# A change to a kernel

A Trainium2 kernel in Tile. Each change is traced through the code before it is run; then its result is given, and at the end why.

## The inputs

From the reference program:

~~~python
D_MODEL = 1024
BATCH = 1
SEQ = 512
DEPTH = 1
CHUNK = 64
Q_BLOCK = 128
ROPE_THETA = 500000.0
EPS = 1e-6
NEG = -1e30
MLA_HEADS = 8
MLA_Q_LORA = 384
MLA_KV_LORA = 256
MLA_NOPE = 64
MLA_ROPE = 32
MLA_V = 64
DSA_HEADS = 8
DSA_HEAD_DIM = 64
DSA_ROT = DSA_HEAD_DIM // 4
IDX_HEADS = 8
IDX_DIM = 64
IDX_ROT = IDX_DIM // 4
DSA_TOPK_MAX = 256
N_GROUPS = 8
EXPERTS_PER_GROUP = 4
N_EXPERTS = N_GROUPS * EXPERTS_PER_GROUP
EXPERT_FF = 256
TOPK_IN_GROUP = 2
IN_SIZES = (
    MLA_Q_LORA,
    MLA_KV_LORA,
    MLA_ROPE,
    DSA_HEADS * DSA_HEAD_DIM,
    DSA_HEADS * DSA_HEAD_DIM,
    DSA_HEADS * DSA_HEAD_DIM,
    IDX_HEADS * IDX_DIM,
    IDX_DIM,
    IDX_HEADS,
    D_MODEL,
    D_MODEL,
)
IN_WIDTH = sum(IN_SIZES)
N_META = 16
CONV_WIDTH = D_MODEL
CONV_KERNEL = 31
RWKV_HEAD = 64
RWKV_HEADS = D_MODEL // RWKV_HEAD
RWKV_WIDTH = RWKV_HEADS * RWKV_HEAD
DECAY_LORA = 64
ICLR_LORA = 64
GATE_LORA = 160
D_FF = 2816
FFN_KERNEL = 3
ALPHA = (2.0 * DEPTH) ** 0.25
def setup_inputs(seed=0):
    out = dict(first_inputs(seed))
    for name, value in second_inputs(seed + 1).items():
        if name != "x":
            out[name + "_2"] = value
    return out
def setup_inputs(seed=0):
    import zlib
    import numpy as np
    out = dict(_drawn_inputs(seed))
    spreads = {}
    factors = {'mla_q_norm_g': 2.944, 'b_router_group': 2.857, 'b_router_expert': 3.609}
    for name, (base, spread) in spreads.items():
        noise = np.random.default_rng([zlib.crc32(name.encode()), seed]).standard_normal(out[name].shape)
        drawn = base * np.exp(spread * noise) if base else spread * noise
        out[name] = __import__('jax').numpy.asarray(drawn.astype(out[name].dtype))
    for name, factor in factors.items():
        out[name] = (out[name] * factor).astype(out[name].dtype)
    return out
~~~

## The kernel

This version passes the check below. Parts that the changes do not touch are left out, as marked.

~~~python
import math
from contextlib import ExitStack
import numpy as np
import concourse.bass as bass
import concourse.tile as tile
from concourse import mybir
from concourse.bass import ds
from concourse._compat import with_exitstack
F32 = mybir.dt.float32
F32R = mybir.dt.float32r
I32 = mybir.dt.int32
AF = mybir.ActivationFunctionType
OP = mybir.AluOpType
# ... lines 14 to 79 left out
def tile_blocks(ctx: ExitStack, tc: tile.TileContext, a, out, dbg=None):
    nc = tc.nc
    V, A, G, TE, SY = nc.vector, nc.scalar, nc.gpsimd, nc.tensor, nc.sync
    X = mybir.AxisListType.X
# ... lines 84 to 86 left out
    sm = front.enter_context(tc.tile_pool(name="small", bufs=1))
    block1 = ExitStack()
    ua, ut, u1 = (block1.enter_context(tc.tile_pool(name=n_, bufs=1, reuse_waits="tile"))
# ... lines 90 to 97 left out
    def U(tag, name, dt=F32, n=512):
        if tag == "H":
            return up.tile([128, 532], dt, name=name, tag=tag, bufs=NU[tag])
        p = {"T": ut, "M": ua, "D": ua, "O": ua, "P": ua}.get(tag, u1)
        return p.tile([128, 512], dt, name=name, tag=tag, bufs=NU[tag])[:, :n]
    def ps(tag, name="ps", n=512):
        return (pm if tag in ("mm", "cb") else pb if tag in ("xg", "ms") else pp).tile([128, 512], F32, name=name, tag=tag, bufs=PS[tag])[:, :n]
# ... lines 105 to 116 left out
    def C(name, rows=128):
        g, o, w = _COFF[name]
        return csts[g][:rows, o:o + w]
    load_consts(0)
    ident = C("ident")
# ... lines 122 to 134 left out
        V.tensor_tensor(l, r, h, op=OP.subtract)
# ... lines 136 to 143 left out
    def wtile1(src, kt, n):
        hs, ls = [], []
# ... lines 146 to 159 left out
        TE.matmul(o, lh, rh, start=start, stop=False)
        TE.matmul(o, lh, rl, start=False, stop=False)
        TE.matmul(o, ll, rh, start=False, stop=stop)
    def rsqrt(x, n, mul, eps):
        p = x.shape[0]
        s = sm.tile([128, 18], F32, name="rsA", bufs=2)[:p, :n]
        y = sm.tile([128, 18], F32, name="rsY", bufs=4)[:p, :n]
        t = sm.tile([128, 18], F32, name="rsT", bufs=2)[:p, :n]
        V.tensor_scalar(s, x, mul, eps, op0=OP.mult, op1=OP.add)
        V.tensor_scalar(y.bitcast(I32), s.bitcast(I32), -0.5, float(0x5f3759df), op0=OP.mult, op1=OP.add)
        for i in range(3):
            V.tensor_tensor(t, y, y, op=OP.mult)
            V.scalar_tensor_tensor(t, t, -0.5, s, op0=OP.mult, op1=OP.mult)
            V.scalar_tensor_tensor(y, t, 1.5, y, op0=OP.add, op1=OP.mult)
        return y
# ... lines 175 to 177 left out
        A.activation(y, x, AF.Sqrt, scale=mul, bias=epst[eps][:p])
# ... lines 179 to 204 left out
    (gmix, gq, gkv, gff), _ = vectors("vec1", [[(a["norm_mix_g"][0], 8), (a["mla_q_norm_g"][0], 3),
                                               (a["mla_kv_norm_g"][0], 2), (a["norm_ffn_g"][0], 8)]])
# ... lines 207 to 221 left out
            p = ps("pt")
# ... lines 223 to 249 left out
        V.tensor_tensor(t[0], x1, co, op=OP.mult)
        V.tensor_tensor(t[1], x_2, si, op=OP.mult)
        V.tensor_tensor(t[2], x_2, co, op=OP.mult)
        V.tensor_tensor(t[3], x1, si, op=OP.mult)
# ... lines 254 to 265 left out
        def body(bp, p, i=i):
# ... lines 267 to 287 left out
    for bp in range(2):
# ... lines 289 to 292 left out
        k2 = U("T", "ki2", n=256).rearrange("p (b s j) -> p b s j", b=2, s=2)
# ... lines 294 to 296 left out
        for s in range(2):
            b = 2 * bp + s
            TE.transpose(p[:, b * 128:(b + 1) * 128], k2[:, s].rearrange("p s j -> p (s j)"), ident)
    evac(kiT, p)
    for bp in range(2):
        for s in range(2):
            b = 2 * bp + s
            for ci, c0, c1, r_ in ((0, 0, 256, rq), (1, 0, 128, rq), (1, 128, 256, rk), (2, 24, 152, rk)):
                v_ = CN[ci, bp][:, s, c0:c1]
                V.tensor_scalar(v_, v_, r_[:, b:b + 1], None, op0=OP.mult)
    cq, ck = [], []
    for lst, gv, f, ci, c0 in ((cq, gq, 0, 0, 0), (cq, gq, 1, 0, 128), (cq, gq, 2, 1, 0),
                               (ck, gkv, 0, 1, 128), (ck, gkv, 1, 2, 24)):
        p = ps("tp")
        for b in range(4):
            TE.transpose(p[:, b * 128:(b + 1) * 128], CN[ci, b // 2][:, b % 2, c0:c0 + 128], ident)
        h_, l_ = U("C", "ch", F32R), U("C", "cl", F32R)
        split_t(h_, l_, p, gv[:, f:f + 1])
        lst.append((h_, l_))
    def heads_fm(c0, tag, name):
        wh, wl = load_w(w_in, c0, 256)
        tms = []
        def body(bp, p):
            d = U("T", "tm").rearrange("p (s c) -> p s c", s=2)
# ... lines 321 to 323 left out
            tms.append(d)
        proj_tm(wh, wl, body)
        res = []
        for f in range(2):
            q = ps("tp")
            for b in range(4):
                TE.transpose(q[:, b * 128:(b + 1) * 128], tms[b // 2][:, b % 2, f * 128:(f + 1) * 128], ident)
            t = U(tag, name)
            evac(t, q)
            res.append(t)
# ... lines 334 to 336 left out
    for bi in (1, 2, 3):
        nk = 128 * (bi + 1)
        sc, wk = (ua.tile([128, nk], F32, name=f"{n_}{bi}") for n_ in ("sc", "wk"))
        for h in range(8):
            if h % 2 == 0:
                pq = [ps("sps", n=nk) for _ in range(2)]
# ... lines 343 to 355 left out
        with tc.high_priority(offset=-PTK):
            for r in range(16):
                m8 = sm.tile([128, 8], F32, name="m8", bufs=2)
                V.max(m8, sc if r == 0 else wk)
                V.match_replace(wk, m8, sc if r == 0 else wk, LOW)
            V.tensor_tensor(wk, wk, sc, op=OP.is_equal)
            V.tensor_scalar(wk, wk, NEG, None, op0=OP.mult)
        sel[bi] = wk
    sel[0] = C("zmask")[:, 384:]
    def attention(bi, qf, kf, v, mask, scale, o_sb):
        nk = 128 * (bi + 1)
        po = ps("po")
        for f in range(2):
            ptbs, ss = [], [ps("sps", n=nk) for _ in range(2)]
# ... lines 370 to 372 left out
            for j in (2 * f, 2 * f + 1):
                s = ss[j % 2]
                st = sm.tile([128, 4], F32, name="st", bufs=5)
# ... lines 376 to 380 left out
                pt = ps("pt", n=nk)
                for kb in range(bi + 1):
                    TE.transpose(pt[:, kb * 128:(kb + 1) * 128], pr[:, kb * 128:(kb + 1) * 128], ident)
                ptb = U("B", "ptb", n=nk)
                evac(ptb, pt)
                ptbs.append(ptb)
# ... lines 387 to 393 left out
    wrt = u1.tile([128, 8, 40], F32, name="wrt")
    SY.dma_start(wrt[:, :, 0:8], kview(a["w_router_group"][0]))
    SY.dma_start(wrt[:, :, 8:40], kview(a["w_router_expert"][0]))
    brt = sm.tile([128, 40], F32, name="brt")
    for c0, nn, src in ((0, 8, a["b_router_group"][0]), (8, 32, a["b_router_expert"][0])):
        SY.dma_start(brt[:, c0:c0 + nn], bass.AP(tensor=src.tensor, offset=src.offset, ap=[[0, 128], [1, nn]]))
    cdr = a["conv_dw_2"][0].rearrange("j c -> (j c)")
    (ln_g, ln_b, mus, w0h, a0h, k_k, k_a, r_k, lxg, lxb, cdb, clg, clb, bgh, l1g, l1b, _, _), vec2 = vectors("vec2", [
# ... lines 402 to 409 left out
        V.tensor_scalar(v_, v_, 0.5, None, op0=OP.mult)
    mu1, k_ah, k_a1 = (cp.tile([128, n_], F32, name=f"vec3{i}") for i, n_ in enumerate((27, 8, 8)))
    V.tensor_scalar(mu1, mus, -1.0, 1.0, op0=OP.mult, op1=OP.add)
    V.tensor_scalar(k_ah, k_a, 0.5, None, op0=OP.mult)
# ... lines 414 to 416 left out
    zm = C("zmask")
    w_uq, w_uk, w_uv = a["w_uq"][0], a["w_uk"][0], a["w_uv"][0]
    def mla_proj(i):
        wh, wl = load_w(w_uq, 384 * i, 384, kt=3)
        qT, kT, va, tq = [], [], [], []
        for b in range(4):
            p = ps("mm", n=384)
# ... lines 424 to 426 left out
            t = U("T", "tq", n=384)
# ... lines 428 to 431 left out
            tq.append(t)
        for h in range(4):
            p = ps("tp")
            for b in range(4):
                TE.transpose(p[:96, b * 128:(b + 1) * 128], tq[b][:, h * 96:(h + 1) * 96], ident)
            t = U("M", "qaT")
            evac(t[:96], p[:96])
            qT.append(t)
        cs = slice(256 * i, 256 * i + 256)
        def src(k0, k1, dst):
            SY.dma_start(dst[:, :2], kview(w_uk)[:, :, cs])
            SY.dma_start(dst[:, 2:], kview(w_uv)[:, :, cs])
        wh, wl = wtile1(src, 4, 256)
        tk = []
        for bp in range(2):
            pk, pv = ps("mm"), ps("mm")
# ... lines 448 to 454 left out
            for s in range(2):
                b = 2 * bp + s
                t = U("T", "tk", n=384)
# ... lines 458 to 460 left out
                tk.append(t)
            t = U("M", "va")
            evac(t, pv)
            va.append(t)
        for h in range(4):
            p = ps("tp")
            for b in range(4):
                TE.transpose(p[:96, b * 128:(b + 1) * 128], tk[b][:, h * 96:(h + 1) * 96], ident)
            t = U("M", "kaT")
            evac(t[:96], p[:96])
            kT.append(t)
        return qT, kT, va
    def split_o(ts, tag):
        res = []
        for t in ts:
            h_, l_ = U(tag, "osh", F32R), U(tag, "osl", F32R)
            halve(t, h_, l_)
            res.append((h_, l_))
        return res
    def mla_attn(qkv):
        qT, kT, va = qkv
        o_sb = [U("O", "oa") for _ in range(2)]
        with tc.high_priority(offset=PAT):
# ... lines 484 to 487 left out
            return split_o(o_sb, "C")
    def dsa_proj(i):
# ... lines 490 to 493 left out
        def body(bp, p):
            t = U("D", "vb")
            evac(t.rearrange("p (s c) -> p s c", s=2), p)
            vb.append(t)
        proj_tm(wh, wl, body)
        return qT, kT, vb
    def dsa_attn(qkv):
        qT, kT, vb = qkv
        o_sb = [U("O", "ob") for _ in range(2)]
        with tc.high_priority(offset=PAT):
# ... lines 504 to 509 left out
    def gates(off, c, tag):
        wh, wl = load_w(w_in, off + 256 * c, 256)
        res = []
        for m in range(2):
            ms = slice(m * 128, (m + 1) * 128)
            pg = ps("mm")
            for k in range(8):
                mm3(pg, wh[k][:, ms], wl[k][:, ms], HH[k], HL[k], k == 0, k == 7)
            t = U(tag, "sg")
            A.activation(t, pg, AF.Sigmoid)
            res.append(t)
        return res
    def oproj(w, c2, osp, body):
        wh, wl = load_w(w, 512 * c2, 512, kt=4)
        for m in range(4):
            ms = slice(m * 128, (m + 1) * 128)
            py = ps("mm")
            for k in range(4):
                mm3(py, wh[k][:, ms], wl[k][:, ms], osp[k][0], osp[k][1], k == 0, k == 3)
# ... lines 529 to 540 left out
        V.tensor_tensor(YA[f], py, YA[f], op=OP.mult)
# ... lines 542 to 545 left out
    for c2 in range(2):
        gb = gates(3816, 2 * c2, "T") + gates(3816, 2 * c2 + 1, "T")
        def body(f, py):
# ... lines 549 to 551 left out
            h_, l_ = U("C", "yh", F32R), U("E", "yl", F32R)
            split_t(h_, l_, t)
            Y.append((h_, l_))
        oproj(a["w_o_b"][0], c2, osb, body)
    x2 = {}
    for b in range(4):
        for s in range(2):
            x2[b, s] = U("H", "x2")
            SY.dma_start(x2[b, s][:, :512], x[b * 128:(b + 1) * 128, s * 512:(s + 1) * 512])
    RS, PLG = [], []
    XD = tc.dram_tile([T1, D], F32, name="rows")
    s8 = sm.tile([128, 8], F32, name="ssf")
    s4 = sm.tile([128, 4], F32, name="ssfs")
    def logits(bp, c):
        if c == 0:
            PLG.append(ps(("tp", "po")[bp]))
        plg = PLG[bp]
        p = ps("pt")
        for b in range(2):
            xb = x2[2 * bp + b, c // 2][:, (c % 2) * 256:(c % 2 + 1) * 256]
            for f in range(2):
                TE.transpose(p[:, (2 * b + f) * 128:(2 * b + f + 1) * 128], xb[:, f * 128:(f + 1) * 128], ident)
# ... lines 574 to 585 left out
    warm = sm.tile([1, 1], F32, name="warm")
    for c in range(4):
# ... lines 588 to 590 left out
        for bp in range(2):
            p = ps("mm")
# ... lines 593 to 606 left out
    lg = sm.tile([128, 4, 40], F32, name="lg")
# ... lines 608 to 620 left out
    ua = ut = u1 = block1.enter_context(tc.tile_pool(name="unitsm", bufs=1, reuse_waits="tile"))
    pp = block1.enter_context(tc.tile_pool(name="psumm", bufs=1, space=PSUM, reuse_waits="tile"))
    pb = block1.enter_context(tc.tile_pool(name="psumd", bufs=1, space=PSUM, reuse_waits="tile"))
    pm = block1.enter_context(tc.tile_pool(name="psumc", bufs=1, space=PSUM, reuse_waits="tile"))
    NU.update({"A": 8, "X": 8, "O": 4, "T": 7, "Z": 4})
    PS.update({"xg": 1, "pg": 2, "py": 2, "ms": 1, "cb": 2})
# ... lines 627 to 631 left out
    w_g, w_u, w_d = a["w_gate"][0], a["w_up"][0], a["w_down"][0]
    def wexp(src, kt):
        n = 1024 // kt
        res = []
        for k0 in range(0, src.shape[1], kt):
            wctr[0] = (wctr[0] + 1) % NWE
            wp, nb = (wa, NWA) if wctr[0] < NWA else (wb, NWE - NWA)
            t = wp.tile([128, 1024], F32, name="we", bufs=nb).rearrange("p (k c) -> p k c", k=kt)
            SY.dma_start(t, src[:, k0:k0 + kt])
            res += [t[:, k] for k in range(kt)]
        return res
    def load_pair(pr_):
        e = 2 * pr_
        def rows4(w):
            return w.rearrange("(s p k) c -> s p k c", s=2, p=128)
        return ([[sum((wexp(rows4(w[e + s])[i], 4) for i in range(2)), []) for s in range(2)] for w in (w_g, w_u)]
                + [[wexp(kview(w_d[e + s]), 1) for s in range(2)]])
    def bcast_row(src, t):
        SY.dma_start(t, bass.AP(tensor=src.tensor, offset=src.offset, ap=[[0, 128], [1, 512]]))
    TB = u1.tile([128, 4, 68], F32R, name="tab")
    V.tensor_copy(TB[:, :, 0::3][:, :, :2], C("tok")[:, :, None].to_broadcast([128, 4, 2]))
    halve(rs4[:, :, None], TB[:, :, 1:2], TB[:, :, 2:3])
    gperm = u1.tile([128, 2, 4], F32, name="gperm")
    SY.dma_start(gperm, a["norm_ffn_g"][0].rearrange("(s p k) -> p s k", s=2, p=128))
# ... lines 656 to 661 left out
    def first_max(v, n, down, name):
        m = st(name + "m", 1)
        V.reduce_max(m, v, axis=X)
        o = st(name + "o", n)
        V.tensor_tensor(o, v, m.to_broadcast([128, 4, n]), op=OP.is_equal)
        V.tensor_tensor(o, o, C(down)[:, None, :].to_broadcast([128, 4, n]), op=OP.mult)
        k = st(name + "k", 1)
        V.reduce_max(k, o, axis=X)
        V.tensor_tensor(o, o, k.to_broadcast([128, 4, n]), op=OP.is_equal)
# ... lines 671 to 680 left out
    V.scalar_tensor_tensor(ig2, o1, LOW, ig, op0=OP.mult, op1=OP.add)
# ... lines 682 to 688 left out
    V.tensor_tensor(d4, o1, o2, op=OP.add)
# ... lines 690 to 693 left out
    ppos = ps("ms")
    f2 = "p b e -> p (b e)"
    TE.matmul(ppos[:, :128], C("tri"), Sl.rearrange(f2), start=True, stop=False)
# ... lines 697 to 701 left out
    cmax = sm.tile([128, 1], F32, name="cmax")
    V.reduce_max(cmax, ppos[:, 128:160], axis=X)
    cnt = sm.tile([128, 1], I32, name="cnt")
    V.tensor_copy(cnt, cmax)
    slot = C("slot")
    def onehots(qd):
        oh = []
        for bp in range(2):
            t = U("T" if qd else "Z", "oh", F32R).rearrange("p (s e j) -> p s e j", s=2, e=4)
            for s in range(2):
                b = 2 * bp + s
                V.tensor_tensor(t[:, s], slot[:, None, :].to_broadcast([128, 4, 64]),
                                pos[:, b, 4 * qd:4 * qd + 4, None].to_broadcast([128, 4, 64]), op=OP.is_equal)
                oh.append(t[:, s].rearrange("p e j -> p (e j)"))
        return oh
    oh0 = onehots(0)
    ex = st("ex", 8)
    V.tensor_tensor(ex, gl, gm.to_broadcast([128, 4, 8]), op=OP.subtract)
    A.activation(ex, ex, AF.Exp)
    sg_ = st("sgr", 1)
    V.reduce_sum(sg_, ex, axis=X)
    V.reciprocal(sg_, sg_)
    w1, w2, e2 = st("w1", 1), st("w2", 1), st("e2x", 1)
    V.tensor_tensor(e2, m2, m1, op=OP.subtract)
    A.activation(e2, e2, AF.Exp)
    V.tensor_scalar(w1, e2, 1.0, None, op0=OP.add)
    V.reciprocal(w1, w1)
    V.tensor_tensor(w2, w1, e2, op=OP.mult)
    V.tensor_tensor(w1, w1, sg_, op=OP.mult)
    V.tensor_tensor(w2, w2, sg_, op=OP.mult)
    c4 = st("c4", 4)
    V.tensor_tensor(c4, o1, w1.to_broadcast([128, 4, 4]), op=OP.mult)
    V.tensor_tensor(d4, o2, w2.to_broadcast([128, 4, 4]), op=OP.mult)
    V.tensor_tensor(c4, c4, d4, op=OP.add)
    spread(Cw, c4)
    if dbg:
        dbg("Cw", Cw)
    halve(Cw, TB[:, :, 4:36], TB[:, :, 36:68])
    A.activation(warm, ex[:1, 0, :1], AF.Silu)
    def gather(pr_, oh):
        pt = ps("ms", n=68)
# ... lines 743 to 762 stand in the diff
            xs = xr[:, 512 * s:512 * s + 512].rearrange("p (f k) -> p k f", k=4)
            for k in range(4):
                TE.transpose(p[:, k], xs[:, k], ident)
# ... lines 766 to 773 stand in the diff
            for k in range(8):
                for s in range(2):
                    TE.matmul(pg[s * 64:(s + 1) * 64, c0:c0 + 256], XG[k][:, s * 64:(s + 1) * 64],
                              w[s][k], start=(k == 0), stop=(k == 7))
        hd = U("T", "hd")
        A.activation(hd[:, :256], pg[:, :256], AF.Silu, scale=cw[:, 0:1])
        V.scalar_tensor_tensor(hd[:, 256:], pg[:, 256:], cw[:, 1:2], hd[:, :256], op0=OP.mult, op1=OP.mult)
        p = ps("ms")
        for f in range(2):
            TE.transpose(p[:, f * 128:(f + 1) * 128], hd[:, 256 + f * 128:256 + (f + 1) * 128], ident)
        hT = U("T", "hT", n=256)
        evac(hT, p[:, :256])
        yp = []
        for hf in range(2):
            py = ps("py")
            for f in range(2):
                for s in range(2):
                    TE.matmul(py[s * 64:(s + 1) * 64], hT[:, f * 128 + s * 64:f * 128 + (s + 1) * 64],
                              wd[s][f][:, hf * 512:(hf + 1) * 512], start=(f == 0), stop=(f == 1))
# ... lines 793 to 800 stand in the diff
            t = U(tags[i], "wo")
            if src.shape[2] == 256:
                SY.dma_start(t.rearrange("p (k c) -> p k c", k=2), src[:, 2 * i:2 * i + 2])
            else:
                SY.dma_start(t, src[:, i // 2, (i % 2) * 512:(i % 2 + 1) * 512])
            res.append(t)
        return res
    nmax = nc.values_load(cnt[0:1, 0:1], min_val=0, max_val=T1)
    with tc.If(nmax > _CAP):
# ... lines 810 to 820 stand in the diff
            for bp in range(2):
                V.tensor_copy(pe_[:, 2 * bp:2 * bp + 2, 2:3], RS[bp][:, :, None])
            for r in range(4):
                oh = U("T", "fo").rearrange("p (b j) -> p b j", b=4)
                sh = sm.tile([128, 8], F32, name="sh", bufs=1)
                for b in range(4):
                    for hf in range(2):
                        V.tensor_scalar(sh[:, 2 * b + hf:2 * b + hf + 1], pe_[:, b, 0:1],
                                        float(BIG + _CAP + 128 * r + 64 * hf), None, op0=OP.subtract)
                        V.tensor_scalar(oh[:, b, hf * 64:(hf + 1) * 64], C("slot64"), sh[:, 2 * b + hf:2 * b + hf + 1],
                                        None, op0=OP.is_equal)
                pg = ps("pg")
                for k in range(8):
                    p = ps("cb", n=128)
                    fs = slice((k % 4) * 128, (k % 4 + 1) * 128)
                    for b in range(4):
                        TE.matmul(p, xp[b, k // 4][:, fs], oh[:, b], start=(b == 0), stop=(b == 3))
                    xg = U("T", "fx", n=128)
                    V.tensor_scalar(xg, p, gff[:, k:k + 1], None, op0=OP.mult)
                    TE.matmul(pg[:, 0:256], xg, wg[k // 2][:, k % 2 * 256:k % 2 * 256 + 256], start=(k == 0), stop=(k == 7), skip_group_check=True)
                    TE.matmul(pg[:, 256:512], xg, wu[k // 2][:, k % 2 * 256:k % 2 * 256 + 256], start=False, stop=(k == 7), skip_group_check=True)
                pc = ps("ms")
                for b in range(4):
                    TE.matmul(pc[:, 0:3], oh[:, b], pe_[:, b], start=(b == 0), stop=(b == 3))
                cw = sm.tile([128, 2], F32, name="fcw", bufs=1)
                V.tensor_copy(cw, pc[:, 1:3])
                V.tensor_tensor(cw[:, 0:1], cw[:, 0:1], cw[:, 1:2], op=OP.mult)
                hd = U("T", "fh")
                A.activation(hd[:, :256], pg[:, :256], AF.Silu, scale=cw[:, 1:2])
                V.scalar_tensor_tensor(hd[:, 256:], pg[:, 256:], cw[:, 0:1], hd[:, :256], op0=OP.mult, op1=OP.mult)
                p = ps("cb")
                for f in range(2):
                    TE.transpose(p[:, f * 128:(f + 1) * 128], hd[:, 256 + f * 128:256 + (f + 1) * 128], ident)
                hT = U("T", "ft", n=256)
                V.tensor_copy(hT, p[:, :256])
                p = ps("cb")
                for b in range(4):
                    TE.transpose(p[:, b * 128:(b + 1) * 128], oh[:, b], ident)
                oT = U("T", "fot")
                V.tensor_copy(oT, p)
                for hf in range(2):
                    py = ps("py")
                    for f in range(2):
                        TE.matmul(py, hT[:, f * 128:(f + 1) * 128], wd[2 * f + hf],
                                  start=(f == 0), stop=(f == 1))
                    yb = U("T", "fy")
                    V.tensor_copy(yb, py)
                    for b in range(4):
# ... lines 869 to 893 stand in the diff
                for hf in range(2):
                    p = ps("cb")
                    for i, (oht, yp) in enumerate(YP):
                        TE.matmul(p, oht[:, bs], yp[hf][0], start=(i == 0), stop=False)
                        TE.matmul(p, oht[:, bs], yp[hf][1], start=False, stop=(i == 1))
                    V.tensor_tensor(xv[b, hf], p, xv[b, hf], op=OP.add)
    gfin = [U("X", "gfin") for _ in range(2)]
    for s in range(2):
        bcast_row(a["final_norm_g"][s * 512:(s + 1) * 512], gfin[s])
    N2 = 528
    TY = 12
    xl, HH, HL = [], [], []
    def entry_stats(b):
        xl.append([U("A", "xl") for _ in range(2)])
        sx, s2, sv = (sm.tile([128, 2], F32, name=n_, bufs=2) for n_ in ("sx", "s2", "sv"))
        mn, rn = sm.tile([128, 1], F32, name="mn", bufs=2), sm.tile([128, 2], F32, name="rn", bufs=2)
        for s in range(2):
            A.activation(U("T", "junk"), xv[b, s], AF.Square, accum_out=s2[:, s:s + 1])
            V.tensor_tensor_reduce(xl[b][s], xv[b, s], gfin[s], 1.0, 0.0, OP.mult, OP.add, sx[:, s:s + 1])
        V.tensor_tensor(mn, sx[:, 0:1], sx[:, 1:2], op=OP.add)
        V.tensor_scalar(mn, mn, -1.0 / D, None, op0=OP.mult)
        for s in range(2):
            A.activation(U("T", "junk"), xl[b][s], AF.Square, bias=mn, accum_out=sv[:, s:s + 1])
        V.tensor_scalar(s2, s2, 1e-5, 0.5 * D * 1e-5 * EPS, op0=OP.mult, op1=OP.add)
        V.tensor_tensor(s2, s2, sv, op=OP.add)
        V.tensor_tensor(rn[:, 0:1], s2[:, 0:1], s2[:, 1:2], op=OP.add)
        A.activation(rn[:, 1:2], rn[:, 0:1], AF.Sqrt, scale=1.0 / D)
        V.reciprocal(rn[:, 0:1], rn[:, 1:2])
        V.tensor_tensor(rn[:, 1:2], mn, rn[:, 0:1], op=OP.mult)
        V.tensor_scalar(xl[b][0], xl[b][0], mn, rn[:, 0:1], op0=OP.add, op1=OP.mult)
        A.activation(xl[b][1], xl[b][1], AF.Identity, scale=rn[:, 0:1], bias=rn[:, 1:2])
    def entry_turn(bp):
        for f in range(0, 8, 2):
            p = ps(("xg", "ms", "cb", "cb")[f // 2])
            for f2 in range(2):
                for b in range(2):
                    TE.transpose(p[:, (2 * f2 + b) * 128:(2 * f2 + b + 1) * 128],
                                 xl[2 * bp + b][f // 4][:, ((f + f2) % 4) * 128:((f + f2) % 4 + 1) * 128], ident)
            for k in range(f, f + 2):
                if bp == 0:
                    HH.append(U("H", "hh", F32R)[:, :N2])
                    HL.append(U("H", "hl", F32R)[:, :N2])
                    halve(mf[:, k], HH[k][:, :16], HL[k][:, :16])
                t = U("T", "hv", n=256)
                q = p[:, (k - f) * 256:(k - f + 1) * 256]
                if k % 2:
                    V.tensor_scalar(t, q, ln_g[:, k:k + 1], ln_b[:, k:k + 1], op0=OP.mult, op1=OP.add)
                else:
                    A.activation(t, q, AF.Identity, scale=ln_g[:, k:k + 1], bias=ln_b[:, k:k + 1])
                cs = slice(16 + bp * 256, 16 + (bp + 1) * 256)
                A.activation(HH[k][:, cs], t, AF.Copy)
                (G if False else V).tensor_tensor(HL[k][:, cs], t, HH[k][:, cs], op=OP.subtract)
# ... lines 946 to 953 left out
    sm = ctx.enter_context(tc.tile_pool(name="small2", bufs=1, reuse_waits="tile"))
    TYN = N2 - TY
# ... lines 956 to 964 left out
    def m2ps(n=264):
        return [m1ps()[:, :n] for _ in range(2)]
# ... lines 967 to 974 left out
    def wtile(pieces, kt, n):
        r = w2p.tile([128, 1024], F32, name="wr", bufs=NU["W"])[:, :kt * n]
        rv = r.rearrange("p (k c) -> p k c", k=kt)
        for ksl, csl, src in pieces:
            SY.dma_start(rv[:, ksl, csl], src)
# ... lines 980 to 1005 left out
    def lerp(ps, mi, rows=128):
# ... lines 1007 to 1009 left out
        for p, q1, q0, d_ in hv(ps, q[:, 1:], q, d):
            A.activation(q1, p[:rows], AF.Copy, scale=mus[:rows, mi:mi + 1])
# ... lines 1012 to 1017 left out
    for m in range(3):
# ... lines 1019 to 1026 left out
        if m == 0:
            A.activation(d[:64], d[:64], AF.Tanh)
            lo_w, lo_a = (UX("L", n_, N2, 5, F32R) for n_ in ("low", "loa"))
            A.activation(lo_w[:64], d[:64], AF.Copy)
            V.tensor_tensor(lo_w[64:], d[:64], lo_w[:64], op=OP.subtract)
            A.activation(lo_a[64:], d[64:], AF.Copy)
            V.tensor_tensor(lo_a[:64], d[64:], lo_a[64:], op=OP.subtract)
            continue
        A.activation(d, d, AF.Tanh, scale=0.5)
        V.tensor_scalar(d, d, 0.5, 0.5, op0=OP.mult, op1=OP.add)
# ... lines 1037 to 1039 left out
        else:
            lo_x = UX("L", "lox", N2, 5, F32R)
            A.activation(lo_x[:32], d, AF.Copy)
            V.tensor_tensor(lo_x[32:64], d, lo_x[:32], op=OP.subtract)
            A.activation(lo_x[64:96], d, AF.Copy)
# ... lines 1045 to 1053 left out
    ARI = [UX("ARI", "ARI", 1024, 2) for _ in range(2)]
    LL = UX("LL", "LL", 2048)
    Q0S = [UX("Q0", "Q0", 256, 2) for _ in range(2)]
    SI = [UX("SI", "SI", 128, 3) for _ in range(3)]
    lwh, lwl = (u2.tile([128, 256], F32R, name=n_, bufs=1) for n_ in ("lwh", "lwl"))
    for t in ARI:
        tv = t.rearrange("p (c x n) -> p c x n", c=4, n=64)
        for o, x_ in ((0, 0), (64, 2)):
            G.tensor_copy(tv[o:o + 64, :, x_], ident[o:o + 64, None, o:o + 64].to_broadcast([64, 4, 64]))
# ... lines 1063 to 1065 left out
    for t in SI:
        G.tensor_copy(t[64:128, 0:64], ident[64:128, 64:128])
        G.tensor_copy(t[0:64, 64:128], ident[0:64, 0:64])
    V.tensor_scalar(lwl, ident[:, 0:1].to_broadcast([128, 256]), 0.0, None, op0=OP.mult)
    LL = c8(LL)
    def stage_p(j, z):
# ... lines 1072 to 1075 left out
        for q in range(3):
# ... lines 1077 to 1080 left out
            rkv.append(lerp(p, 8 * q + j))
        z.r, z.k, z.v = rkv
        lr = u2.tile([128, 256], F32, name="lwr", bufs=1)
        for i, w_ in enumerate((wdu, aup)):
            for p0 in (0, 64):
                SY.dma_start(lr[p0:p0 + 64, i * 128:(i + 1) * 128], w_[:, cs])
        A.activation(lwh, lr, AF.Copy)
        for p0, c0 in ((0, 0), (64, 128)):
            V.tensor_tensor(lwl[p0:p0 + 64, c0:c0 + 128], lr[p0:p0 + 64, c0:c0 + 128], lwh[p0:p0 + 64, c0:c0 + 128],
                            op=OP.subtract)
        gr = u2.tile([128, 256], F32, name="lgr", bufs=1)
        SY.dma_start(gr[:, :128], gup[:128, cs])
        for p0 in (0, 32, 64):
            SY.dma_start(gr[p0:p0 + 32, 128:], gup[128:, cs])
        gh, gl = (u2.tile([128, n_], F32R, name=n__, bufs=2) for n_, n__ in ((256, "lgh"), (128, "lgl")))
        halve(gr[:, :128], gh[:, :128], gl)
        A.activation(gh[:96, 128:], gr[:96, 128:], AF.Copy)
        V.tensor_tensor(gh[64:96, 128:], gr[64:96, 128:], gh[64:96, 128:], op=OP.subtract)
# ... lines 1099 to 1108 left out
        A.activation(lw, lw, AF.Copy, scale=-0.5 * math.exp(-0.5), bias=-0.5 * math.exp(-0.5))
# ... lines 1110 to 1112 left out
        A.activation(an, ka, AF.Copy, scale=-0.5, bias=-0.5)
        A.activation(ka, ka, AF.Identity, scale=k_ah[:, jj], bias=k_a1[:, jj])
        z.lw, z.an, z.ka = lw, an, ka
    def stage_x(j, z):
        jj = slice(j, j + 1)
        r_, k_, v_, lw, an = z.r, z.k, z.v, z.lw, z.an
        P_ = P1("P")
        V.tensor_tensor_scan(lw, smask, lw, 0.0, op0=OP.mult, op1=OP.add)
        A.activation(P_, lw, AF.Exp)
        PC = z.PC = u2.tile([128, 9], F32, name="PC", bufs=3)
        A.activation(PC[:, 0:8], P_[:, 79::64], AF.Copy)
        A.activation(PC[:, 8:9], P_[:, 15:16], AF.Copy)
        iP = lw
        A.activation(iP, lw, AF.Exp, scale=-1.0)
        sq = P1("sq")
        A.activation(sq, k_, AF.Square, scale=k_k[:, jj])
        for s in range(2):
            s_ = slice(s * 264, (s + 1) * 264)
            pn = xps()[:, :264]
            TE.matmul(pn, C("blk"), sq[:, s_], start=True, stop=True)
# ... lines 1133 to 1135 left out
        BK = [c4(UX("BK", "BK", 512, 2)) for _ in range(2)]
# ... lines 1137 to 1139 left out
        for i in range(2):
# ... lines 1141 to 1144 left out
            A.activation(AR[i][:, :, 3, 0:1], kc[:, :, 0:1], AF.Copy, scale=k_k[:, jj])
            V.tensor_tensor(AR[i][:, :, 1], c4(r_[:, t0:t0 + 256]), c4(P_[:, t0:t0 + 256]), op=OP.mult)
        V.scalar_tensor_tensor(AR0[:, 1:16], k_[:, 1:16], k_k[:, jj], P_[:, 0:15], op0=OP.mult, op1=OP.mult)
        A.activation(AR0[:, 0:1], k_[:, 0:1], AF.Copy, scale=k_k[:, jj])
        V.tensor_tensor(AR0[:, 32:48], r_[:, 0:16], P_[:, 0:16], op=OP.mult)
        t = P1("ba")
        V.scalar_tensor_tensor(t, k_, k_k[:, jj], an, op0=OP.mult, op1=OP.mult)
        V.tensor_tensor(t, t, sq, op=OP.mult)
        k2 = z.ka
        V.tensor_tensor(k2, k_, k2, op=OP.mult)
# ... lines 1155 to 1159 left out
        SA = [c8(UX("SA", "SA", 512, 2)) for _ in range(2)]
        QQ = [UX("QQ", "QQ", 1024, 2).rearrange("p (c x n) -> p c x n", c=4, n=64) for _ in range(2)]
        for i in range(2):
            pp_ = [c4(xps()) for _ in range(2)]
            for c in range(4):
                for h in range(2):
                    hs = slice(h * 64, (h + 1) * 64)
                    TE.matmul(pp_[h][:, c], BK[i][hs, c], AR[i][hs, c, 1::2], start=True, stop=True)
            for h in range(2):
                V.tensor_tensor(QQ[i][:, :, 1 + h], pp_[h][:, :, 0:64],
                                C("cmask")[:, None, 64:128].to_broadcast([128, 4, 64]), op=OP.mult)
                V.tensor_tensor(SA[h][:, 4 * i:4 * i + 4], pp_[h][:, :, 64:128],
                                C("cmask")[:, None, 0:64].to_broadcast([128, 4, 64]), op=OP.mult)
            pt = c4(xps())
            for c in range(4):
                TE.transpose(pt[:, c], BK[i][:, c], ident)
            A.activation(QQ[i][:, :, 0::3], pt.rearrange("p c (h n) -> p c h n", h=2), AF.Copy)
# ... lines 1177 to 1179 left out
        for h in range(2):
            p = p0[:64, h * 64:(h + 1) * 64]
            TE.matmul(p, BK0[h * 64:(h + 1) * 64], AR0[h * 64:(h + 1) * 64], start=True, stop=True)
            V.tensor_tensor(SC0[:, h], p, C("cmask0", 64), op=OP.mult)
            A.activation(Q0[:64, 64 + 64 * h:96 + 64 * h], SC0[:, h, 32:64], AF.Copy)
# ... lines 1185 to 1187 left out
        TE.matmul(pv[0:16, 0:128], v_[:, 0:16], C("cen"), start=True, stop=True)
        A.activation(WV0[32:48], pv[0:16, 0:128].rearrange("p (h v) -> p h v", h=2), AF.Copy)
        pv = c4(xps())
        for c in range(4):
            TE.matmul(pv[:, c], v_[:, 16 + 128 * c:144 + 128 * c], C("cen"), start=True, stop=True)
        for o in range(2):
            A.activation(LL[64:128, o::2, 64:192], pv[o * 64:(o + 1) * 64], AF.Copy)
        V.scalar_tensor_tensor(r_, r_, r_k[:, jj], k2, op0=OP.mult, op1=OP.mult)
        bv = z.bv = UX("bv", "bv", N2, 2)
        for s in range(2):
            pb = xps()
            s_ = slice(s * 264, (s + 1) * 264)
            TE.matmul(pb[:, :264], C("blk"), r_[:, s_], start=True, stop=True)
            V.tensor_tensor(bv[:, s_], pb[:, :264], v_[:, s_], op=OP.mult)
        pt = p0[:, 256:384]
        TE.transpose(pt[:64, 0:128], BK0, ident)
        A.activation(Q0[:64].rearrange("p (x n) -> p x n", n=64)[:, 0::3],
                     pt[:64, 0:128].rearrange("p (h n) -> p h n", h=2), AF.Copy)
        RT = c8(UX("RT", "RT", 1024))
        for i in range(2):
            p = c4(xps())
            for c in range(4):
                TE.transpose(p[:64, c], AR[i][:, c, 3], ident)
            for h in range(2):
                hs = slice(h * 64, (h + 1) * 64)
                A.activation(RT[hs, 4 * i:4 * i + 4, hs], p[:64, :, hs], AF.Copy)
# ... lines 1214 to 1218 left out
        for h in range(2):
            hs = slice(h * 64, (h + 1) * 64)
            A.activation(RT[hs, :, 64 - h * 64:128 - h * 64], p[hs], AF.Copy)
# ... lines 1222 to 1226 left out
        A.activation(LV0, p[:, 0:64], AF.Copy)
        NX = UX("NX", "NX", 512, 3).rearrange("p (c w t) -> p c w t", c=8, w=2)
        NX0 = S1("NX0")[:, :64].rearrange("p (w t) -> p w t", w=2)
        id32 = C("id32")
        G.memset(NX0[:, 0], 0.0)
        for h in range(2):
            for q in range(2):
                qs, po_ = slice(q * 32, q * 32 + 32), h * 64 + q * 32
                A.activation(NX[po_:po_ + 32, :, 0], SA[h][qs, :, q * 32:q * 32 + 32], AF.Copy)
            V.tensor_copy(NX0[h * 64:h * 64 + 32, 0], SC0[0:32, h, 0:32])
        for st_ in range(5):
# ... lines 1238 to 1252 left out
            if not last:
                A.activation(nx[:, :, 0], p[:, :, 0], AF.Copy)
            NX = nx
        p0 = xps()
        for st_ in range(4):
# ... lines 1258 to 1271 left out
            if not last:
                A.activation(nx[:, 0], p[:, 0], AF.Copy)
# ... lines 1274 to 1279 left out
        for h in range(2):
            for q in range(2):
                ps_ = slice(h * 64 + q * 32, h * 64 + q * 32 + 32)
                A.activation(X64[ps_, :, q * 32:q * 32 + 32], NX[ps_, :, 1], AF.Copy)
            A.activation(No[h * 64:h * 64 + 32], SA[h][0:32, :, 32:64], AF.Copy)
# ... lines 1285 to 1291 left out
        for h in range(2):
            hi = slice(h * 64 + 32, h * 64 + 64)
            A.activation(ZT[hi], p[hi, :, 0:32], AF.Copy)
# ... lines 1295 to 1300 left out
        for h in range(2):
            lo = slice(h * 64, h * 64 + 32)
            A.activation(X64[lo, :, 32:64], p[lo, :, 0:32], AF.Copy)
# ... lines 1304 to 1307 left out
        for h in range(2):
            A.activation(WV0[:32, h], p[h * 64:h * 64 + 32, 0:64], AF.Copy)
        for i in range(2):
            p = c4(xps())
            for c in range(4):
                for h in range(2):
                    hs = slice(h * 64, (h + 1) * 64)
                    TE.matmul(p[hs, c], X64[hs, 4 * i + c], RT[hs, 4 * i + c], start=True, stop=True,
                              tile_position=(h * 64, h * 64))
            A.activation(LL[0:64, 4 * i:4 * i + 4, 0:128], p[0:64], AF.Copy)
            V.tensor_copy(LL[0:64, 4 * i:4 * i + 4, 128:256], p[64:128])
        GE = z.GE = [UX("GE", "GE", 1024, 4).rearrange("p (c h n) -> p c h n", c=4, h=2) for _ in range(2)]
        for i in range(2):
            for h in range(2):
# ... lines 1322 to 1329 left out
                A.activation(GE[i][vs, :, h], p[vs], AF.Copy)
    def stage_y(j, z):
        jj = slice(j, j + 1)
        Yt = u2.tile([128, 576], F32, name="Yt", tag="Y", bufs=3).rearrange("p (c v) -> p c v", c=9)
        for g in range(3):
            p = yps()[:, :384].rearrange("p (c h v) -> p c h v", c=3, h=2)
            for i in range(3):
# ... lines 1337 to 1342 left out
                if c < 7:
# ... lines 1344 to 1346 left out
                    A.activation(S[64:128, 64:128], p[64:128, i, 1], AF.Copy, scale=pc_[64:128])
# ... lines 1348 to 1353 left out
        V.reduce_sum(vs, sq, axis=X)
# ... lines 1355 to 1357 left out
        for c0, c1 in ((0, 1), (1, 9)):
            pt = c8(yps())
            for c in range(c0, c1):
                for h in range(2):
                    hs, ts = slice(64 * h, 64 * h + 64), slice(64 - 64 * h, 128 - 64 * h)
# ... lines 1363 to 1415 left out
    def ln_fm(ts, body, order):
        hs = [[t[:, s * M2:(s + 1) * M2] for t in ts] for s in range(2)]
# ... lines 1418 to 1452 left out
        return tc.high_priority(offset=tc.cur_priority - (B0 + STEP * j + OFF[stage]))
# ... lines 1454 to 1482 left out
    def U(tag, name, dt=F32):
        return (up if tag == "H" else u3).tile([128, 532], dt, name=name, tag=tag, bufs=NU[tag])
# ... lines 1485 to 1488 left out
    for j in range(7):
        r_, l_, h_ = U("R", "osr")[:, :TYN], U("R", "osl", F32R)[:, :TYN], U("R", "osh", F32R)[:, :TYN]
# ... lines 1491 to 1497 left out
        A.activation(t, t, AF.Silu, scale=clg[:, f:f + 1], bias=clb[:, f:f + 1])
# ... lines 1499 to 1518 left out
    with tc.high_priority(offset=OFF["r"]):
# ... lines 1520 to 1524 left out
        V.tensor_tensor(YR[f], sg, YR[f], op=OP.add)
# ... lines 1526 to 1531 left out
    def wo_half(f, s, wh, wl):
        p = m1ps()[:, :M2]
        cs, hs = slice(s * M2, (s + 1) * M2), slice(TY + s * M2, TY + (s + 1) * M2)
# ... lines 1535 to 1585 left out
    def last_norm(b, sums):
# ... lines 1587 to 1596 left out
        r_ = q[:, 1:2]
# ... lines 1598 to 1669 left out
~~~

## The check

Each version is built for the chip and then run in the instruction-level simulator with its race detector on. The run must end, and the outputs must be finite and agree with the reference within bounds. A version can fail by a data race, a semaphore race, a deadlock, NaN or inf, wrong values, a read of memory that it has not written, or a refusal by the build. The simulator fills memory that was never written with NaN and refuses most reads of bytes that still belong to an earlier tile. Tile gives a tile its slot at its first write; tiles of one tag take their slots in the order in which the code first writes them, while other ready work may be reordered; a deadlock over slots is found when the kernel is built.

## Change 1, to the kernel above

~~~diff
--- before.py
+++ after.py
@@ -743,20 +743,21 @@
         o0 = (pr_ % 2) * 128
         for b in range(4):
             TE.matmul(pt, oh[b][:, o0:o0 + 128], TB[:, b], start=(b == 0), stop=(b == 3))
-        ix = u1.tile([128, 1], I32, name="ix", bufs=4)
+        ix = u1.tile([128, 1], I32, name="ix", bufs=2)
         V.tensor_copy(ix, pt[:, 0:1])
         xr = u1.tile([128, 1024], F32, name="xr", bufs=3)
         G.indirect_dma_start(xr, None, XD[:, :], bass.IndirectOffsetOnAxis(ap=ix[:, :1], axis=0))
-        tb = u1.tile([128, 68], F32, name="tb", bufs=3)
-        A.activation(tb, pt, AF.Copy)
-        oht = U("T", "oht", F32R)
-        V.tensor_scalar(oht, C("iota"), tb[:, 0:1], None, op0=OP.is_equal)
-        cw = sm.tile([128, 2], F32, name="cw", bufs=4)
-        V.tensor_tensor(cw[:, 0:1], tb[:, 1:2], tb[:, 2:3], op=OP.add)
+        cw = u1.tile([128, 3], F32, name="cw", bufs=4)
+        A.activation(cw, pt[:, 0:3], AF.Copy)
+        V.tensor_tensor(cw[:, 0:1], cw[:, 1:2], cw[:, 2:3], op=OP.add)
         for s in range(2):
             hs, e = slice(64 * s, 64 * s + 64), 4 + 2 * pr_ + s
-            V.tensor_tensor(cw[hs, 1:2], tb[hs, e:e + 1], tb[hs, e + 32:e + 33], op=OP.add)
+            A.activation(cw[hs, 1:3], pt[hs, e:e + 33:32], AF.Copy)
+        V.tensor_tensor(cw[:, 1:2], cw[:, 1:2], cw[:, 2:3], op=OP.add)
         V.tensor_tensor(cw[:, 1:2], cw[:, 0:1], cw[:, 1:2], op=OP.mult)
+        V.tensor_copy(cw[:, 2:3], ix)
+        return xr, cw
+    def turn(xr):
         XG = []
         for s in range(2):
             p = ps("xg").rearrange("p (k j) -> p k j", k=4)
@@ -766,8 +767,8 @@
             t = U("X", "xg").rearrange("p (k j) -> p k j", k=4)
             V.tensor_tensor(t, p, gperm[:, s, :, None].to_broadcast([128, 4, 128]), op=OP.mult)
             XG += [t[:, k] for k in range(4)]
-        return oht, cw, XG
-    def pair(pr_, oht, cw, XG):
+        return XG
+    def pair(pr_, cw, XG):
         wg, wu, wd = load_pair(pr_) if pr_ else first
         pg = ps("pg")
         for c0, w in ((0, wg), (256, wu)):
@@ -793,8 +794,12 @@
             h_, l_ = U("O", "yph", F32R), U("Z", "ypl", F32R)
             split_t(h_, l_, py)
             yp.append((h_, l_))
+        oht = U("T", "oht", F32R)
+        V.tensor_scalar(oht, C("iota"), cw[:, 2:3], None, op0=OP.is_equal)
         return oht, yp
     first = load_pair(0)
+    RG = [gather(i, oh0) for i in range(2)]
+    XN = turn(RG[0][0])
     def wover(src, tags):
         res = []
         for i in range(4):
@@ -810,11 +815,11 @@
         xp = {}
         for b in range(4):
             for s in range(2):
-                xp[b, s] = U("A", "xp")
+                xp[b, s] = U("H", "xp")[:, :512]
                 SY.dma_start(xp[b, s], XD[b * 128:(b + 1) * 128, s * 512:(s + 1) * 512])
         with tc.For_i(0, E_, 1) as ei:
             wg, wu, wd = (wover(w_[ds(ei, 1)].rearrange("o (k p) c -> p (o k) c", p=128), t_)
-                          for w_, t_ in ((w_g, "XXXX"), (w_u, "XXXX"), (w_d, "OOOO")))
+                          for w_, t_ in ((w_g, "AAAA"), (w_u, "AAAA"), (w_d, "OOOO")))
             pe_ = sm.tile([128, 4, 3], F32, name="pe_")
             V.tensor_copy(pe_[:, :, 0:1], pos[:, :, ds(ei, 1)])
             V.tensor_copy(pe_[:, :, 1:2], Cw[:, :, ds(ei, 1)])
@@ -869,25 +874,37 @@
                         p = ps("cb")
                         TE.matmul(p, oT[:, b * 128:(b + 1) * 128], yb, start=True, stop=True)
                         V.tensor_tensor(xv[b, hf], p, xv[b, hf], op=OP.add)
-    mt = [U("T", "meta")[:16] for _ in range(2)]
-    st6 = sm.tile([16, 12], F32, name="st6")
-    mv = sm.tile([16, 2], F32, name="mv")
-    for s in range(2):
-        SY.dma_start(mt[s], a["meta_tokens_2"][:, s * 512:(s + 1) * 512])
-        V.bn_stats(st6[:, 6 * s:6 * s + 6], mt[s])
-    V.bn_aggr(mv, st6)
-    r_ = rsqrt(mv[:, 1:2], 1, 1.0, 1e-5)
-    pmt = ps("ms")
-    for s in range(2):
-        V.tensor_scalar(mt[s], mt[s], mv[:, 0:1], r_, op0=OP.subtract, op1=OP.mult)
+    def meta_rows():
+        mt = [U("T", "meta")[:16] for _ in range(2)]
+        st6 = sm.tile([16, 12], F32, name="st6")
+        mv = sm.tile([16, 2], F32, name="mv")
+        for s in range(2):
+            SY.dma_start(mt[s], a["meta_tokens_2"][:, s * 512:(s + 1) * 512])
+            V.bn_stats(st6[:, 6 * s:6 * s + 6], mt[s])
+        V.bn_aggr(mv, st6)
+        r_ = rsqrt(mv[:, 1:2], 1, 1.0, 1e-5)
+        pmt = ps("ms")
+        for s in range(2):
+            V.tensor_scalar(mt[s], mt[s], mv[:, 0:1], r_, op0=OP.subtract, op1=OP.mult)
+        for f in range(8):
+            TE.transpose(pmt[:, f * 16:(f + 1) * 16], mt[f // 4][:, (f % 4) * 128:(f % 4 + 1) * 128], ident[:16, :16])
+            V.tensor_scalar(mf[:, f], pmt[:, f * 16:(f + 1) * 16], ln_g[:, f:f + 1], ln_b[:, f:f + 1],
+                            op0=OP.mult, op1=OP.add)
     mf = u1.tile([128, 8, 16], F32, name="mf")
-    for f in range(8):
-        TE.transpose(pmt[:, f * 16:(f + 1) * 16], mt[f // 4][:, (f % 4) * 128:(f % 4 + 1) * 128], ident[:16, :16])
-        V.tensor_scalar(mf[:, f], pmt[:, f * 16:(f + 1) * 16], ln_g[:, f:f + 1], ln_b[:, f:f + 1],
-                        op0=OP.mult, op1=OP.add)
     for qd in range(8):
-        oh = onehots(qd) if qd else oh0
-        YP = [pair(2 * qd + i, *gather(2 * qd + i, oh)) for i in range(2)]
+        YP = []
+        for i in range(2):
+            pr_ = 2 * qd + i
+            if pr_ % 2 == 0 and pr_ < 14:
+                oh = onehots(qd + 1)
+                RG += [gather(pr_ + 2 + k, oh) for k in range(2)]
+            cw = RG[pr_][1]
+            xg = XN
+            if pr_ < 15:
+                XN = turn(RG[pr_ + 1][0])
+            YP.append(pair(pr_, cw, xg))
+        if qd == 2:
+            meta_rows()
         with tc.high_priority(offset=-200):
             for b in range(4):
                 bs = slice(b * 128, (b + 1) * 128)
~~~

### Trace

1. The diff, in order:
   - `ix` bufs go from 4 to 2.
   - `tb` is removed, and `cw` becomes three columns in `u1` with bufs=4. It is filled by ScalarE from PSUM `pt` (tag "ms").
   - `cw[:, 2:3]` receives the token number from `ix`.
   - `gather` now returns `xr, cw`, and the transposes move to `turn` (PSUM "xg", SBUF tag "X").
   - `oht` (tag "T") is written at the end of `pair`.
   - Gathers 0 and 1 and `turn` 0 come before the `If`.
   - In the `If`, `xp` moves from tag A to H, and `wg`/`wu` move from X to A.
   - The meta-token code becomes `meta_rows()`, called at `qd == 2`.
   - The main loop gathers one quad ahead and turns one pair ahead.

2. Columns of `cw`. TB is filled by `TB[:, :, 0::3][:, :, :2]`, which puts tokens in columns 0 and 3. `halve(rs4..., TB[:, :, 1:2], TB[:, :, 2:3])` fills columns 1 and 2, and Cw's parts are 4:36 and 36:68.
   - `A.activation(cw, pt[:, 0:3], AF.Copy)` gives token, high, low.
   - The add puts high + low in column 0. Then `pt[hs, e:e+33:32]` names e and e+32.
   - First trip: pr_=0, s=0, e=4, columns 4 and 36. Middle: pr_=7, s=1, e=19, columns 19 and 51. Last: pr_=15, s=1, e=35, columns 35 and 67, and the slice end 68 equals n=68.
   - Columns 1 and 2 are summed and multiplied by column 0, as the old lines did from `tb`. Both halves s=0 and s=1 are written before the full-height add. The values agree.

3. Does `cw[:, 2:3]` hold what `oht` needs? Formerly it was `tb[:, 0:1]`, the fp32 token. Now `V.tensor_copy(ix, pt[:, 0:1])` makes an integer and `V.tensor_copy(cw[:, 2:3], ix)` returns it to fp32. Tokens are small integers, and the Trainium skill's VectorE page calls integer operands exact below 2^24. An empty slot gives 0 in both versions, with a zero coefficient, so `hd` is zero there. `iota` is compared with the same number.

4. Legality of the new operands. ScalarE reads fp32 PSUM with a two-element step of 32 words, which starts on an element boundary. The outputs are SBUF at partitions 0 and 64. The pointer scalar `cw[:, 2:3]` is fp32 [128, 1]. ScalarE and VectorE both read the "ms" bank of `pt`; could they collide? They are instructions on one tile, and Tile orders same-bank accesses of two engines. The ScalarE write to `cw[hs, 1:3]` after VectorE's read of columns 1 and 2 is a dependency on one tile, also tracked.

5. Ring of `xr`, three slots.
   - Before the loop, xr0 and xr1 are written and `turn` reads xr0.
   - At pr_=0, gathers 2 and 3 write xr2 (slot 2) and xr3 (slot 0). The reader of xr0 is already traced, so slot 0 can be released. Then `turn` 1 reads xr1.
   - At pr_=1, `turn` 2 reads xr2.
   - At pr_=2, gathers 4 and 5 need the slots of xr1 and xr2, both already read; xr3 alone is pending.
   - At pr_=12, gathers 14 and 15 take the slots of xr11 and xr12, while xr13 is pending.
   - Live at most three. No writer waits on a later reader.

6. Ring of `cw`, four slots. After gathers 2 and 3, cw0 to cw3 are live and pair 0 has yet to run. At pr_=2, gathers 4 and 5 reuse cw0 and cw1, whose last readers (the `oht` compares of pairs 0 and 1) are traced already. At pr_=12, cw14 and cw15 replace cw10 and cw11, and pairs 10 and 11 are done. It fits exactly.
   - `ix` with two slots: readers are the indirect DMA and the copy, both within its own gather, so ix2 waits only on gather 0.

7. Tag T, seven slots. In one quad the order is two `oh`, then `hd`, `hT`, `oht` twice. The `oh` tiles end with the gathers directly after them, and `hd` and `hT` end inside `pair`. The two `oht` live until the accumulations under `high_priority(offset=-200)`. Can those delayed accumulations starve T? They need only `oht`, `yp`, a "cb" bank and `xv`, none of which is a later T tile. At qd=2, `meta` adds two while two `oht` are held, four in all. No cycle. The last gather is 14 + 1 = 15, and `onehots(7)` is the last one-hot set.

8. Tag Z, four slots. `oh0` holds two. Its readers, gathers 0 and 1, now come before the `If`, so pairs 0 and 1 can place `ypl` 0 to 3. Tag O holds four `yph` per quad, as its bufs allow.

9. Tag X, eight slots, and PSUM. XN holds two X tiles, and `turn` ahead makes four live. PSUM "xg" with one buffer is freed by the multiply after each four transposes. "ms" with one buffer passes through gather, pair and `pmt` in turn, and each user is evacuated before the next in code order. None holds one "ms" tile while awaiting another.

10. The `If`. XN's X tiles cross it, which is why eight weights no longer use X. `wg` and `wu` take eight A slots. Formerly eight `xp` tiles filled A, whose count is 8, so A was empty there; now `xp` sits in H.
   - Does H hold eight more? H takes eight `x2` tiles, and later `HH` and `HL` take sixteen at once, so its count is at least sixteen; eight plus eight fits that. What `xv` occupies and `NU["H"]` itself are in left-out lines. Nothing printed shows a shortage.
   - `U("H", "xp")[:, :512]` matches the DMA's [128, 512] and the later slices.
   - PSUM "ms" and T have no reader pending across the block.

11. Order of data before the early gathers. TB receives `halve(Cw, ...)` ahead of the `gather` calls, `oh0` exists, and XD is a tracked DRAM tile. The `If` only reads XD. `gperm` is loaded before `turn` 0.

12. `meta_rows`. Its closure finds `mf`, assigned before the loop; `ln_g`, `ident` and `sm` still have the earlier bindings at the call. All eight columns of `mf` are written at qd=2, and the printed reader `halve(mf[:, k], ...)` is in `entry_turn`, defined after. The names `mt`, `mv`, `pmt` become local; no printed line reads them later.

13. Growth is negative.

14. Weighing: no certain fault came out. The riskiest new access is xr3 going into xr0's slot, closed by `XN = turn(RG[0][0])` standing before the loop. The remaining doubt is the H count for `xp`. The version should pass.

Verdict before the run: it passes the check (chance of passing: 80 in 100).

### Result

The version passed the check. It also gave the right result on a Trainium2 chip.

## Why change 1 passed

A near version deadlocked:

~~~text
DeadlockException: Deadlock detected!
Tile ps_6090 (needed by I-6091, InstMatmult from kernel.py::766) is waiting for a slot of tag 'xg' of pool 'psumd' (bufs=1); all of that tag's slots are held by ps_6083.
Tile wo_5417 (needed by I-5388, BassTileConditionalBlock from kernel.py::814) is waiting for a slot of tag 'X' of pool 'unitsm' (bufs=8); only 2 of that tag's slots are held (by xg_5365, xg_5372), but this control-flow block can't start until as many are free as its body uses.
[cut]
~~~

From that version to this one:

~~~diff
--- before.py
+++ after.py
@@ -816,9 +816,9 @@
         for b in range(4):
             for s in range(2):
-                xp[b, s] = U("A", "xp")
+                xp[b, s] = U("H", "xp")[:, :512]
                 SY.dma_start(xp[b, s], XD[b * 128:(b + 1) * 128, s * 512:(s + 1) * 512])
         with tc.For_i(0, E_, 1) as ei:
             wg, wu, wd = (wover(w_[ds(ei, 1)].rearrange("o (k p) c -> p (o k) c", p=128), t_)
-                          for w_, t_ in ((w_g, "XXXX"), (w_u, "XXXX"), (w_d, "OOOO")))
+                          for w_, t_ in ((w_g, "AAAA"), (w_u, "AAAA"), (w_d, "OOOO")))
             pe_ = sm.tile([128, 4, 3], F32, name="pe_")
             V.tensor_copy(pe_[:, :, 0:1], pos[:, :, ds(ei, 1)])
~~~

The place where this could most easily have broken is the overflow block under `tc.If(nmax > _CAP)`. The change moves `XN = turn(RG[0][0])` ahead of that block. Its two X tiles are first written before the block, and their readers, the matmuls of `pair` 0, come after it.

In the near version the block still took eight X tiles for `wg` and `wu` (`"XXXX"` twice). The message gives the rule: the block "can't start until as many are free as its body uses". X has bufs=8 and two slots were held, by `xg_5365` and `xg_5372`, so six were free. Those two are likely XN's tiles. `pair` 0's matmuls write a `pg` tile that the code first writes after the block's `pg` tiles, and tiles of one tag take their slots in that order, so neither could move. The wait on `xg` in `psumd` at a transpose stands beside it; the cut message does not show the whole cycle.

The passing version takes those weights from A with `"AAAA"`, and `xp` moves to H with `xp[b, s] = U("H", "xp")[:, :512]`, leaving A's eight slots for the eight weights. The block then asks X for nothing. The near version differs only in these lines, so its run shows what they prevent.

The trace in hindsight. Step 10 decided it: "XN's X tiles cross it, which is why eight weights no longer use X", with A holding eight. It did not state the rule that the block, as the message puts it for X, "can't start until as many are free as its body uses"; the message supplies that.

Step 13 is right for `u1`, which gains four small `cw`, but it leaves out that `cw` had bufs=4 before too, in `sm`. It moved to `u1` and went from two columns to three. The net is still a shrink.

Step 14 ranked the slot of xr0 as the riskiest access; the near run shows that the riskier place was X across the block.

Step 10 left `NU["H"]` and what `xv` occupies to left-out lines; the pass settles that H has room in this build.

To carry over. When work that fills a tag is moved ahead of a Tile conditional block and its readers stay behind the block, count that tag's slots still held at the block against the slots the block's body takes: the block starts only when that many are free.
